# A change to a kernel

A Trainium2 kernel in Tile for eight cores. Each change is traced through the code before it is run; then its result is given, and at the end why.

## The inputs

From the reference program:

~~~python
D_MODEL = 1024
BATCH = 1
SEQ = 1024
DEPTH = 1
HEAD_DIM = 64
DIL_GROUPS = ((128, 1), (512, 4), (2048, 16))
N_GROUPS = 3
HEADS_PER_GROUP = 4
N_ATTN_HEADS = N_GROUPS * HEADS_PER_GROUP
ATTN_W = N_ATTN_HEADS * HEAD_DIM
ATTN_OUT_W = HEADS_PER_GROUP * HEAD_DIM
BLK = 128
SGU_CHUNK = 128
SGU_GROUPS = 4
SGU_W = 512
SGU_GROUP_W = SGU_W // SGU_GROUPS
N_BRANCH = 2
IN_W = 3 * ATTN_W + 2 * SGU_W + N_BRANCH * D_MODEL
MEM_LEN = 256
MEM_HEADS = 4
MEM_HEAD_DIM = 128
MEM_W = MEM_HEADS * MEM_HEAD_DIM
D_FF = -(-8 * D_MODEL // (3 * 256)) * 256
EPS = 1e-6
kernel_name = "hybrid_dilated_attn_sgu_gated_block"
_drawn_inputs = setup_float32
def setup_float32(seed: int = 0) -> dict:
    key = jax.random.key(0)
    ks = jax.random.split(key, 24)
    f32 = jnp.float32
    def nrm(k, shape, scale):
        return jax.random.normal(k, shape, f32) * scale
    def gain(k, shape):
        return 1.0 + 0.02 * jax.random.normal(k, shape, f32)
    L = DEPTH
    return {
        "x": nrm(ks[0], (BATCH, SEQ, D_MODEL), 1.0),
        "mem": nrm(ks[1], (BATCH, MEM_LEN, D_MODEL), 1.0),
        "g_mix": gain(ks[2], (L, D_MODEL)),
        "w_in": nrm(ks[3], (L, D_MODEL, IN_W), D_MODEL ** -0.5),
        "b_gate": nrm(ks[4], (L, N_BRANCH * D_MODEL), 0.1),
        "w_sgu_spatial": nrm(ks[5], (L, SGU_GROUPS, SGU_CHUNK, SGU_CHUNK), 0.5 * SGU_CHUNK ** -0.5),
        "b_sgu_spatial": 1.0 + nrm(ks[6], (L, SGU_GROUPS, SGU_CHUNK), 0.1),
        "g_sgu": gain(ks[7], (L, SGU_W)),
        "w_branch_attn": nrm(ks[8], (L, ATTN_OUT_W, D_MODEL), ATTN_OUT_W ** -0.5),
        "w_branch_sgu": nrm(ks[9], (L, SGU_W, D_MODEL), SGU_W ** -0.5),
        "w_out": nrm(ks[10], (L, D_MODEL, D_MODEL), D_MODEL ** -0.5),
        "g_cross": gain(ks[11], (L, D_MODEL)),
        "g_mem": gain(ks[12], (L, D_MODEL)),
        "w_q_cross": nrm(ks[13], (L, D_MODEL, MEM_W), D_MODEL ** -0.5),
        "w_kv_cross": nrm(ks[14], (L, D_MODEL, 2 * MEM_W), D_MODEL ** -0.5),
        "w_o_cross": nrm(ks[15], (L, MEM_W, D_MODEL), MEM_W ** -0.5),
        "g_ffn": gain(ks[16], (L, D_MODEL)),
        "w_gate_up": nrm(ks[17], (L, D_MODEL, 2 * D_FF), D_MODEL ** -0.5),
        "w_down": nrm(ks[18], (L, D_FF, D_MODEL), D_FF ** -0.5),
        "g_final": gain(ks[19], (D_MODEL,)),
    }
def setup_float32(seed=0):
    import zlib
    import numpy as np
    out = dict(_drawn_inputs(seed))
    spreads = {}
    factors = {'g_mix': 5.16,
     'b_gate': 3.449,
     'g_sgu': 8.0,
     'g_cross': 8.0,
     'g_mem': 8.0,
     'g_ffn': 11.137,
     'g_final': 8.031}
    for name, (base, spread) in spreads.items():
        noise = np.random.default_rng([zlib.crc32(name.encode()), seed]).standard_normal(out[name].shape)
        drawn = base * np.exp(spread * noise) if base else spread * noise
        out[name] = __import__('jax').numpy.asarray(drawn.astype(out[name].dtype))
    for name, factor in factors.items():
        out[name] = (out[name] * factor).astype(out[name].dtype)
    return out
def setup_inputs():
    return {k: jnp.asarray(v).astype(jnp.bfloat16) for k, v in setup_float32(0).items()}
~~~

## The kernel

This version passes the check below. Parts that the changes do not touch are left out, as marked.

~~~python
import math
import numpy as np
import ml_dtypes
import concourse.bass as bass
from concourse import mybir
from concourse.libnrt import PhysicalAddress
from concourse.replica_groups import logical_to_physical_core_id
from concourse.kernels.custom_comms.operand import get_peer_info
BF = mybir.dt.bfloat16
H = mybir.dt.float16
F32 = mybir.dt.float32
ACT = mybir.ActivationFunctionType
ALU = mybir.AluOpType
AX = mybir.AxisListType
G8 = [list(range(8))]
DIL = (1, 4, 16)
WIN = (128, 512, 2048)
EPS = 1e-6
NEG = -1e30
BLK = [(2, 3), (2, 2), (1, 2), (0, -1), (1, 1), (2, 1), (0, 0), (0, 1), (1, 0), (2, 0)]
FIRST = {0: 6, 1: 3, 2: 1, 3: 0}
def _slopes():
    def pow2(n):
        start = 2.0 ** (-8.0 / n)
        return [start ** (i + 1) for i in range(n)]
    s = pow2(8) + pow2(16)[0::2][:4]
    return np.array(sorted(s, reverse=True), dtype=np.float32).reshape(3, 4)
def _bias_table():
    sl = _slopes()
    out = np.zeros((8, 128, 10, 128), np.float32)
    i = np.arange(128)
    for core in range(8):
        p, h = core // 4, core % 4
        tq = 2 * i + p
        for b, (g, dlt) in enumerate(BLK):
            if g == 0 and dlt == -1:
                own = 2 * np.arange(64) + p
                oth = 2 * np.arange(64) + (1 - p)
                tk = np.concatenate([own, oth]) - 128
            elif g == 0:
                tk = 2 * i + (p if dlt == 0 else 1 - p)
            else:
                tk = 2 * i + p - 256 * dlt
            d = tq[:, None] - tk[None, :]
            ok = (d >= 0) & (d % DIL[g] == 0) & (d // DIL[g] <= WIN[g] // DIL[g])
            out[core, :, b, :] = np.where(ok, -sl[g, h] * d, NEG)
    return out
def _tril_mask():
    sp = np.concatenate([2 * np.arange(64) + 1, 2 * np.arange(64)])
    tp = np.concatenate([2 * np.arange(64), 2 * np.arange(64) + 1])
    return (tp[None, :] >= sp[:, None]).astype(np.float32)
def _phys(logical, node):
    return PhysicalAddress.from_phys(logical_to_physical_core_id(logical, node), node_id=node)
def input_shard_spec():
    return {"w_kv_cross": (None, None, ("core_a", "core_b", "hbm"))}
def kernel(tc, ins, outs):
    nc = tc.nc
    cst = np.zeros((128, 384), np.float32)
    cst[:, 0:128] = np.eye(128)
    cst[:, 128:256] = _tril_mask()
    cst[:, 256:384] = 1.0 / 128
    cst_d = nc.inline_tensor(cst.astype(np.float16), name="cst")
    bias_d = nc.inline_tensor(_bias_table().reshape(8, 128, 1280), name="biastab")
    ncd = nc.allow_non_contiguous_dma(reason="small vectors and permuted rows")
    ET = mybir.EngineType
    with ncd, tc.manual_schedule(engines={ET.PE, ET.Activation, ET.DVE, ET.SP}), tc.sbuf_pool(name="keep", bufs=1) as kp, tc.sbuf_pool(name="slots", bufs=1) as sp, \
            tc.psum_pool(name="psum", bufs=1) as ps:
        def slot(i, shape, name, dt=BF):
            return sp.tile(shape, dt, name=name, tag=f"s{i}", bufs=1)
        ident = kp.tile([128, 384], H, name="ident")
        eyeb = kp.tile([128, 128], BF, name="eyeb")
        gv = kp.tile([24, 128], BF, name="gv")
        gT = kp.tile([128, 24], F32, name="gT")
        bgh = kp.tile([128, 2], F32, name="bgh")
        bgl = kp.tile([128, 2], BF, name="bgl")
        gfb = kp.tile([128, 1024], BF, name="gfb")
        xo = kp.tile([128, 1024], BF, name="xo")
        xT = kp.tile([128, 8, 128], BF, name="xT")
        wba = kp.tile([128, 2, 1024], BF, name="wba")
        gr = kp.tile([128, 8, 2, 128], H, name="gr")
        uvr = kp.tile([128, 8, 128], H, name="uvr")
        yr = kp.tile([64, 8, 64], H, name="yr")
        kva = kp.tile([128, 8, 256], H, name="kva")
        mB = kp.tile([128, 8, 128], H, name="mB")
        kvs = kp.tile([128, 256], H, name="kvs")
        yT = kp.tile([64, 512], H, name="yT")
        y2 = kp.tile([128, 2, 128], H, name="y2")
        mA = kp.tile([128, 8, 128], H, name="mA")
        mg = kp.tile([128, 8, 128], H, name="mg")
        st = kp.tile([128, 64], F32, name="st")
        dum = kp.tile([128, 2], F32, name="dum")
        xs = [slot(i, [128, 4, 1024], f"xs{i}") for i in range(2)]
        aT = [slot(4 + i, [128, 8, 512], f"aT{i}", H) for i in range(2)]
        wbs = slot(6, [128, 4, 1024], "wbs")
        wout = [slot(7 + i, [128, 8, 512], f"wout{i}") for i in range(2)]
        wq = slot(9, [128, 8, 512], "wq")
        mem = kp.tile([128, 2, 1024], BF, name="mem")
        nc.sync.dma_start(out=ident[:], in_=cst_d[:, :])
        nc.sync.dma_start(out=mem[:], in_=ins["mem"][0].rearrange("(t p) d -> p t d", p=128))
        nhalf = kp.tile([128, 8], F32, name="nhalf")
        nc.gpsimd.memset(nhalf[:], -0.5)
        ones = kp.tile([128, 128], F32, name="ones")
        ones1 = kp.tile([1, 128], BF, name="ones1")
        nc.gpsimd.memset(ones1[:], 1.0)
        gfr = kp.tile([1, 1024], BF, name="gfr")
        onesh = kp.tile([128, 2], H, name="onesh")
# ... lines 107 to 110 left out
        def rsqrt(dst, ms, w=1):
            nc.gpsimd.tensor_scalar(out=dst, in0=ms, scalar1=EPS, scalar2=None, op0=ALU.add)
            nc.gpsimd.tensor_tensor(out=dst, in0=dst, in1=nhalf[:, 0:w], op=ALU.pow)
        with tc.sbuf_pool(name="pa", bufs=1) as pa, tc.sbuf_pool(name="pw", bufs=2) as pw:
            w1 = pa.tile([128, 8, 576], BF, name="w1")
            wuv = pa.tile([128, 8, 128], BF, name="wuv")
            wgl = pa.tile([128, 8, 256], BF, name="wgl")
            wkv = pa.tile([128, 8, 128], BF, name="wkv")
            gmv = pa.tile([128, 8], BF, name="gmv")
            gm = pa.tile([128, 8], F32, name="gm")
            mT = pa.tile([128, 8, 256], BF, name="mT")
            wkvg = pa.tile([128, 8, 128], H, name="wkvg")
            bias = pa.tile([128, 10, 128], F32, name="bias")
            qA = pa.tile([128, 512], H, name="qA")
            qC = pa.tile([128, 512], H, name="qC")
            kp0 = pa.tile([128, 1024], H, name="kp0")
            kp1 = pa.tile([128, 512], H, name="kp1")
            kp2 = pa.tile([128, 512], H, name="kp2")
            v0 = pa.tile([128, 12, 128], H, name="v0")
            v12 = pa.tile([128, 4, 2, 128], H, name="v12")
            uvs = pa.tile([128, 8, 128], H, name="uvs")
            gts = pa.tile([128, 8, 2, 128], H, name="gts")
            junk = pa.tile([128, 1024], BF, name="junk")
            junk2 = pa.tile([128, 1024], BF, name="junk2")
            rB = pa.tile([128, 512], F32, name="rB")
            gsb = pa.tile([128, 512], BF, name="gsb")
            bsb = pa.tile([1, 4, 128], BF, name="bsb")
            wsn = pa.tile([128, 4, 128], BF, name="wsn")
            wsp = pa.tile([128, 4, 128], BF, name="wsp")
            wsT = pa.tile([128, 4, 128], H, name="wsT")
            vn = pa.tile([128, 4, 128], H, name="vn")
            wsR = pa.tile([128, 4, 128], H, name="wsR")
            ys = pa.tile([128, 4, 128], H, name="ys")
            pid = nc.sync.partition_id()
            par = pid // 4
            hd = pid % 4
            xv = ins["x"][0].rearrange("(t i p) d -> i t p d", p=2, i=128)
            wi = ins["w_in"][0].rearrange("(k p) n -> p k n", p=128)
            def load_x(half):
                sel = par if half == 0 else 1 - par
                for t in range(4):
                    nc.sync.dma_start(out=xs[half][:, t, :],
                                      in_=xv[:, t, bass.ds(sel, 1), :].rearrange("i o d -> i (o d)"))
            wig = ins["w_in"][0][:, 0:2304].rearrange("(k p) (z h n) -> p k z h n", p=128, h=4, n=64)
            def load_w1(dst, zs, ks=slice(0, 8)):
                for i, z in enumerate(zs):
                    nc.sync.dma_start(out=w1[:, ks, dst + 64 * i:dst + 64 * i + 64],
                                      in_=wig[:, ks, z, bass.ds(hd, 1), :].rearrange("p k o n -> p k (o n)"))
            def load(dst, name):
                nc.sync.dma_start(out=dst, in_=ins[name][0].rearrange("(k p) n -> p k n", p=128))
            for i, n in enumerate(("g_mix", "g_cross", "g_ffn")):
                nc.scalar.dma_start(out=gv[8 * i:8 * i + 8, :], in_=ins[n][0].rearrange("(k p) -> k p", p=128))
            load_x(0)
            nc.scalar.dma_start(out=gfr[:], in_=ins["g_final"][:].unsqueeze(0))
            load_w1(0, (0, 1), slice(0, 4))
            load_w1(0, (0, 1), slice(4, 8))
            load_w1(128, (2, 5, 4, 3))
            load_x(1)
            nc.sync.dma_start(out=wuv[:], in_=wi[:, :, bass.ds(pid * 128 + 2304, 128)])
            load_w1(384, (6, 7, 8))
            nc.sync.dma_start(out=gmv[:], in_=ins["g_mem"][0].rearrange("(p k) -> p k", p=128))
            nc.sync.dma_start(out=bgl[:], in_=ins["b_gate"][0, bass.ds(pid * 256, 256)].rearrange("(k p) -> p k", p=128))
            nc.sync.dma_start(out=wkv[:], in_=ins["w_kv_cross"][0].rearrange("(p k) n -> p k n", p=128))
            nc.sync.dma_start(out=bias[:], in_=bias_d[bass.ds(pid, 1), :, :].rearrange("o p (b f) -> p (o b) f", b=10))
            nc.sync.dma_start(out=wgl[:], in_=wi[:, :, bass.ds(pid * 256 + 3328, 256)])
            wsv = ins["w_sgu_spatial"][0].rearrange("g (i p) s -> p i g s", p=2)
            for p in range(2):
                nc.sync.dma_start(out=wsn[64 * p:64 * p + 64, :, :], in_=wsv[p])
            nc.sync.dma_start(out=bsb[:].rearrange("p a b -> p (a b)"), in_=ins["b_sgu_spatial"][0].rearrange("g t -> (g t)").unsqueeze(0))
            nc.sync.dma_start(out=gsb[:], in_=ins["g_sgu"][0].unsqueeze(0).to_broadcast([128, 512]))
            load(wbs[:], "w_branch_sgu")
            load(wba[:], "w_branch_attn")
            xc = ins["x"][0].rearrange("(c i p) d -> i c p d", p=2, i=64)
            for p in range(2):
                nc.sync.dma_start(out=xo[64 * p:64 * p + 64, :],
                                  in_=xc[:, bass.ds(pid, 1), p, :].rearrange("i o d -> i (o d)"))
            nc.vector.memset(junk2[:], 0.0)
            wps = ps.tile([128, 512], F32, name="mm", tag="w", bufs=4)
            for _ in range(8):
                nc.tensor.matmul(wps[:], lhsT=junk2[:, 0:128], rhs=junk2[:, 0:512], start=True, stop=True)
            nc.vector.tensor_copy(eyeb[:], ident[:, 0:128])
            def vectors():
                gps = ps.tile([128, 24], BF, name="gps", tag="w", bufs=4)
                nc.tensor.transpose(gps[:], gv[:], eyeb[0:24, 0:24])
                nc.vector.tensor_copy(gT[:], gps[:])
# ... lines 196 to 200 left out
            def stats_x(half):
                for t in range(4 - half):
                    c = 4 * half + t
                    nc.scalar.activation(out=junk[:], in_=xs[half][:, t, :], func=ACT.Square, scale=1.0 / 32, accum_out=st[:, c:c + 1])
            xn = slot(2, [128, 4, 1024], "xn", H)
            def norm_x():
                rsqrt(st[:, 12:16], st[:, 4:8], 4)
                for t in range(4):
                    nc.vector.tensor_scalar(out=xn[:, t, :], in0=xs[1][:, t, :], scalar1=st[:, 12 + t:13 + t], scalar2=None, op0=ALU.mult)
            xt2 = {}
            def trans_x(half):
                dt = H if half else BF
                big = ps.tile([128, 6, 512], dt, name="xt", tag="q4", bufs=1)
                small = xt2[0] if half == 0 else ps.tile([128, 2, 512], dt, name="xt2", tag="w", bufs=4)
                xsrc, eye = (xn, ident[:, 0:128]) if half else (xs[0], eyeb[:])
                for t in range(4):
                    if half == 0 and t == 2:
                        vectors()
                    for k in range(8):
                        dst = big[:, k] if k < 6 else small[:, k - 6]
                        nc.tensor.transpose(dst[:, t * 128:(t + 1) * 128], xsrc[:, t, k * 128:(k + 1) * 128], eye)
                for k in range(8):
                    dst = aT[half][:, k, :]
                    if k < 6:
                        nc.vector.tensor_scalar(out=dst, in0=big[:, k], scalar1=gT[:, k:k + 1], scalar2=None, op0=ALU.mult)
                    else:
                        nc.scalar.activation(out=dst, in_=small[:, k - 6], func=ACT.Copy, scale=gT[:, k:k + 1])
            def bcast_r():
                rsqrt(st[:, 8:12], st[:, 0:4], 4)
                diag = pw.tile([128, 512], F32, name="tmp")
                nc.vector.tensor_tensor(out=diag[:].rearrange("p (a b) -> p a b", a=4), in0=ident[:, 0:128].unsqueeze(1).to_broadcast([128, 4, 128]),
                                        in1=st[:, 8:12].unsqueeze(2).to_broadcast([128, 4, 128]), op=ALU.mult)
                o = ps.tile([128, 512], F32, name="mm", tag="w", bufs=4)
                nc.tensor.matmul(o[:], lhsT=ones[:], rhs=diag[:], start=True, stop=True)
                nc.scalar.copy(rB[:], o[:])
            def mulr(dst, o, p0, p1, scale=1.0):
                nc.vector.scalar_tensor_tensor(out=dst, in0=o[p0:p1, :], scalar=scale, in1=rB[p0:p1, :], op0=ALU.mult, op1=ALU.mult)
            def mmT(w, c0, half):
                o = ps.tile([128, 512], F32, name="mm", tag="w", bufs=4)
                for k in range(8):
                    nc.tensor.matmul(o[:], lhsT=w[:, k, c0:c0 + 128], rhs=aT[half][:, k, :], start=(k == 0), stop=(k == 7))
                return o
            def uv(half):
                o = mmT(wuv, 0, half)
                tmp = o
                if half == 0:
                    tmp = pw.tile([128, 512], F32, name="tmp")
                    mulr(tmp[:], o, 0, 128)
                nc.scalar.activation(out=uvs[:, :, half * 64:(half + 1) * 64], in_=tmp[:].rearrange("p (s f) -> p s f", s=8), func=ACT.Gelu_apprx_tanh)
            def own_v(t2):
                o = ps.tile([128, 2, 192], F32, name="mm", tag="w", bufs=4)
                for t in range(2):
                    for k in range(8):
                        nc.tensor.matmul(o[:, t, :], lhsT=aT[0][:, k, (2 * t2 + t) * 128:(2 * t2 + t + 1) * 128], rhs=w1[:, k, 384:576],
                                         start=(k == 0), stop=(k == 7))
                for t in range(2):
                    tt = 2 * t2 + t
                    r = st[:, 8 + tt:9 + tt]
                    for d, a, rr in ((v12[:, tt, :, 0:64], o[:, t, 64:192].rearrange("p (a b) -> p a b", a=2), r), (v0[:, tt, 0:64], o[:, t, 0:64], r),
                                     (v0[0:64, 8 + tt, 0:64], o[64:128, t, 0:64], r[64:128])):
                        if t2 == 0:
                            nc.vector.tensor_scalar(out=d, in0=a, scalar1=rr, scalar2=None, op0=ALU.mult)
                        else:
                            nc.scalar.activation(out=d, in_=a, func=ACT.Copy, scale=rr)
            def mem_stats():
                for t in range(2):
                    nc.scalar.activation(out=junk[:], in_=mem[:, t, :], func=ACT.Square, scale=1.0 / 32, accum_out=st[:, 16 + t:17 + t])
                rsqrt(st[:, 18:20], st[:, 16:18], 2)
            def mem_weights():
                nc.gpsimd.tensor_copy(gm[:], gmv[:])
                for k in range(8):
                    nc.vector.tensor_scalar(out=wkvg[:, k, :], in0=wkv[:, k, :], scalar1=gm[:, k:k + 1], scalar2=None, op0=ALU.mult)
            def mem_trans():
                for k4 in range(2):
                    tp = ps.tile([128, 4, 256], BF, name="mm", tag="w", bufs=4)
                    if k4 == 0:
                        xt2[0] = ps.tile([128, 2, 512], BF, name="xt2", tag="w", bufs=4)
                    for k in range(4):
                        for t in range(2):
                            nc.tensor.transpose(tp[:, k, t * 128:(t + 1) * 128], mem[:, t, 4 * k4 + k::8], eyeb[:])
                    nc.vector.tensor_copy(mT[:, 4 * k4:4 * k4 + 4, :], tp[:])
            def mem_kv():
                o = ps.tile([128, 2, 128], F32, name="mm", tag="w", bufs=4)
                for t in range(2):
                    for k in range(8):
                        nc.tensor.matmul(o[:, t, :], lhsT=mT[:, k, t * 128:(t + 1) * 128], rhs=wkvg[:, k, :], start=(k == 0), stop=(k == 7))
                for t in range(2):
                    nc.scalar.activation(out=kvs[:, t * 128:(t + 1) * 128], in_=o[:, t, :], func=ACT.Copy, scale=st[:, 18 + t:19 + t])
                with tc.collective(replica_groups=G8, shared_outs=[kva[:]], sems=1, stream="kv") as cc:
                    (recv,) = cc.sems
                    inc = cc.remote_dma_broadcast_einops(kva[:], kvs[:], remote_sem=recv, repeat="R p f -> S p R f")
                    cc.wait_inc(recv, inc, acquire=[kva[:]])
            mem_trans()
            for n in range(2):
                o = ps.tile([128, 512], F32, name="gfp", tag="w", bufs=4)
# ... lines 296 to 305 left out
            nc.vector.tensor_tensor_reduce(out=junk2[:], in0=xs[1][:, 3, :], in1=xs[1][:, 3, :], scale=1.0 / 1024, scalar=0.0,
                                           op0=ALU.mult, op1=ALU.add, accum_out=st[:, 7:8])
            stats_x(1)
            o = mmT(w1, 256, 0)
# ... lines 310 to 312 left out
            mem_stats()
            uv(0)
            own_v(0)
            trans_x(1)
            own_v(1)
            mem_weights()
            uv(1)
            nc.scalar.copy(wout[0][0:1, 0, 0:2], dum[0:1, 0:2])
            nc.scalar.activation(out=dum[:, 1:2], in_=dum[:, 0:1], func=ACT.Exp)
            with tc.collective(replica_groups=G8, shared_outs=[uvr[:]], sems=1, stream="uv") as cc:
                (recv,) = cc.sems
                inc = cc.remote_dma_broadcast_einops(uvr[:], uvs[:], remote_sem=recv, rearrange="R p S f -> S p R f")
                cc.wait_inc(recv, inc, acquire=[uvr[:]])
            o = mmT(w1, 320, 1)
            nc.scalar.copy(kp0[0:64, 512:1024], o[0:64, :])
            vT = pw.tile([128, 512], H, name="tmp")
            nc.scalar.copy(vT[64:128, :], o[64:128, :])
            mem_kv()
            o = ps.tile([128, 4, 64], H, name="mm", tag="w", bufs=4)
            for t in range(4):
                nc.tensor.transpose(o[:, t, :], vT[64:128, t * 128:(t + 1) * 128], ident[64:128, 64:128])
            nc.vector.tensor_copy(v0[:, 4:8, 0:64], o[:])
            nc.vector.tensor_copy(v0[64:128, 8:12, 0:64], o[64:128])
            Ps, PTs = {}, {}
            def scores(*js):
                big = ps.tile([128, 16, 128], F32, name="sc", tag="q4", bufs=1)
                scs = [big[:, 6:16] if j == 0 else big[:, 0:10] for j in js]
                for j, sc in zip(js, scs):
                    scores_mm(j, sc)
                for j, sc in zip(js, scs):
                    soft(j, sc)
            def scores_mm(j, sc):
                f = FIRST[j]
                for b in range(f, 10):
                    g, dl = BLK[b]
                    if g == 0:
                        c = 2 * j - 1
                        if dl == -1:
                            rhs = kp0[:].rearrange("p (q n) -> p q n", q=2)[:, :, c * 64:(c + 1) * 64]
                        else:
                            rhs = kp0[:, dl * 512 + j * 128:dl * 512 + (j + 1) * 128]
                        lhs = qA
                    elif g == 1:
                        rhs, lhs = kp1[:, (j - dl) * 128:(j - dl + 1) * 128], qA
                    else:
                        rhs, lhs = kp2[:, (j - dl) * 128:(j - dl + 1) * 128], qC
                    nc.tensor.matmul(sc[:, b, :], lhsT=lhs[:, j * 128:(j + 1) * 128], rhs=rhs, start=True, stop=True)
            def soft(j, sc):
                f = FIRST[j]
                S = pw.tile([128, 10, 128], F32, name="S")
                nc.vector.tensor_tensor_reduce(out=S[:, f:, :], in0=sc[:, f:, :], in1=bias[:, f:, :], scale=-1.0, scalar=3e38,
                                               op0=ALU.add, op1=ALU.min, accum_out=st[:, 20 + j:21 + j])
                P = pw.tile([128, 10, 128], H, name="P", bufs=4)
                nc.scalar.activation(out=P[:, f:, :], in_=S[:, f:, :], func=ACT.Exp, bias=st[:, 20 + j:21 + j], scale=-1.0,
                                     accum_out=st[:, 24 + j:25 + j])
                Ps[j] = P
            def normP(j):
                f = FIRST[j]
                nc.vector.reciprocal(st[:, 28 + j:29 + j], st[:, 24 + j:25 + j])
                nc.vector.tensor_scalar(out=Ps[j][:, f:, :], in0=Ps[j][:, f:, :], scalar1=st[:, 28 + j:29 + j], scalar2=None, op0=ALU.mult)
            def transP(j):
                f = FIRST[j]
                PT = pw.tile([128, 10, 128], H, name="PT")
                for lo, hi in ((f, 5), (max(5, f), 10)):
                    if hi <= lo:
                        continue
                    tp = ps.tile([128, 5, 128], H, name="tp", tag="w", bufs=4)
                    for b in range(lo, hi):
                        nc.tensor.transpose(tp[:, b - lo, :], Ps[j][:, b, :], ident[:, 0:128])
                    if lo < 5 or j == 0:
                        nc.vector.tensor_copy(PT[:, lo:hi, :], tp[:, 0:hi - lo, :])
                    else:
                        nc.scalar.copy(PT[:, lo:hi, :], tp[:, 0:hi - lo, :])
                PTs[j] = PT
            def pv(j):
                f = FIRST[j]
                yp = ps.tile([128, 128], F32, name="mm", tag="w", bufs=4)
                for b in range(f, 10):
                    g, dl = BLK[b]
                    if g == 0:
                        lhs = v0[:, (7 if dl == -1 else 4 * dl) + j, :]
                    elif g == 1:
                        lhs = v12[:, j - dl, 0, :]
                    else:
                        lhs = v12[:, j - dl, 1, :]
                    nc.tensor.matmul(yp[:], lhsT=lhs, rhs=PTs[j][:, b, :], start=(b == f), stop=(b == 9))
                nc.vector.tensor_copy(yT[:, j * 128:(j + 1) * 128], yp[0:64, :])
            def gate_mm(m, half):
                return mmT(wgl, m * 128, half)
            def gate_ev(o, m, half):
                tmp = o
                if half == 0:
                    tmp = pw.tile([128, 512], F32, name="tmp")
                    mulr(tmp[:], o, 0, 128)
                nc.scalar.activation(out=gts[:, :, m, half * 64:(half + 1) * 64], in_=tmp[:].rearrange("p (s f) -> p s f", s=8),
                                     func=ACT.Tanh, bias=bgh[:, m:m + 1], scale=0.5)
            def gate(m, half):
                gate_ev(gate_mm(m, half), m, half)
            def send_gates():
                with tc.collective(replica_groups=G8, shared_outs=[gr[:]], sems=1, stream="gate") as cc:
                    (recv,) = cc.sems
                    inc = cc.remote_dma_broadcast_einops(gr[:].rearrange("p r m f -> p r (m f)"), gts[:].rearrange("p r m f -> p r (m f)"),
                                                         remote_sem=recv, rearrange="R p S f -> S p R f")
                    cc.wait_inc(recv, inc, acquire=[gr[:]])
            def spatial_w():
                tp = ps.tile([128, 4, 128], BF, name="mm", tag="w", bufs=4)
                for g in range(4):
                    nc.tensor.transpose(tp[:, g, :], wsp[:, g, :], eyeb[:])
                nc.vector.tensor_tensor(out=wsT[:], in0=tp[:], in1=ident[:, 128:256].unsqueeze(1).to_broadcast([128, 4, 128]), op=ALU.mult)
# ... lines 422 to 428 left out
            def sgu_norm():
                vp = ps.tile([128, 4, 128], H, name="mm", tag="w", bufs=4)
                for g in range(4):
                    nc.tensor.transpose(vp[:, g, :], uvr[:, 4 + g, :], ident[:, 0:128])
                nc.scalar.activation(out=junk[:, 0:512], in_=vp[:].rearrange("p a b -> p (a b)"), func=ACT.Square, scale=512 ** -0.5, accum_out=st[:, 32:33])
                vps_.append(vp)
                rsqrt(st[:, 33:34], st[:, 32:33])
            vps_ = []
            def sgu_v():
                vp = vps_[0]
                nc.vector.tensor_tensor(out=vn[:].rearrange("p a b -> p (a b)"), in0=vp[:].rearrange("p a b -> p (a b)"), in1=gsb[:], op=ALU.mult)
            def sgu_scale():
                nc.vector.tensor_scalar(out=wsR[:], in0=wsT[:], scalar1=st[:, 33:34], scalar2=None, op0=ALU.mult)
            def sgu_mix():
                mix = ps.tile([128, 512], F32, name="mm", tag="w", bufs=4)
                nc.tensor.matmul(mix[:], lhsT=ones1[:], rhs=gfr[:, 0:512], start=True, stop=False)
                for g in range(4):
                    nc.tensor.matmul(mix[:, g * 128:(g + 1) * 128], lhsT=vn[:, g, :], rhs=wsR[:, g, :], start=False, stop=(g == 3))
                mixs.append(mix)
            mixs = []
            def sgu_out():
                nc.vector.tensor_tensor(out=ys[:].rearrange("p a b -> p (a b)"), in0=mixs[0][:], in1=uvr[:, 0:4, :].rearrange("p a b -> p (a b)"), op=ALU.mult)
            def branch_b(hf):
                o = ps.tile([128, 4, 128], F32, name="mm", tag="w", bufs=4)
                for m in range(4):
                    for kk in range(4):
                        nc.tensor.matmul(o[:, m, :], lhsT=wbs[:, kk, (hf * 4 + m) * 128:(hf * 4 + m + 1) * 128], rhs=ys[:, kk, :], start=(kk == 0), stop=(kk == 3))
                return o
            def branch_b_ev(o, hf):
                for p in range(2):
                    nc.vector.scalar_tensor_tensor(out=mB[:, hf * 4:hf * 4 + 4, p * 64:(p + 1) * 64],
                                                   in0=g1[:, hf * 4:hf * 4 + 4, (1 - p) * 64:(2 - p) * 64], scalar=1.0,
                                                   in1=o[:, :, p * 64:(p + 1) * 64], op0=ALU.add, op1=ALU.mult)
            wov = ins["w_out"][0].rearrange("(k p) n -> p k n", p=128)
            for n in range(2):
                nc.sync.dma_start(out=wout[n][:], in_=wov[:, :, n * 512:(n + 1) * 512])
            load(wq[:], "w_q_cross")
            wo = slot(0, [128, 4, 1024], "wo")
            load(wo[:], "w_o_cross")
            scores(3)
            spatial_w()
            nc.vector.tensor_scalar(out=bgh[:], in0=bgl[:], scalar1=0.5, scalar2=None, op0=ALU.mult)
            gate(0, 0)
            normP(3)
            sgu_norm()
            scores(2)
            sgu_v()
            gate(0, 1)
            transP(3)
            normP(2)
            scores(1, 0)
            w_early = [slot(2 + i, [128, 8, 2, 256], f"gu{i}") for i in range(2)]
            nc.vector.memset(w_early[0][0:1, 0:1, 0:1, 0:1], 0.0)
            gate(1, 0)
            sgu_scale()
            pv(3)
            transP(2)
            sgu_mix()
            normP(1)
            normP(0)
            sgu_out()
            wqs = slot(1, [128, 8, 512], "wqs", H)
            def scale_q(ks):
                for k in ks:
                    nc.vector.tensor_scalar(out=wqs[:, k, :], in0=wq[:, k, :], scalar1=gT[:, 8 + k:9 + k], scalar2=None, op0=ALU.mult)
            scale_q(range(2))
            o = gate_mm(1, 1)
            gate_ev(o, 1, 1)
            send_gates()
            transP(1)
            transP(0)
            pv(2)
            pv(1)
            pv(0)
            with tc.collective(replica_groups=G8, shared_outs=[yr[:]], sems=1, stream="y") as cc:
                (recv,) = cc.sems
                inc = cc.remote_dma_broadcast_einops(yr[:], yT[:].rearrange("p (s f) -> p s f", s=8), remote_sem=recv,
                                                     rearrange="R p S f -> S p R f")
                cc.wait_inc(recv, inc, acquire=[yr[:]])
            nc.vector.memset(w_early[0][0:1, 0:1, 1:2, 0:1], 0.0)
            scale_q(range(2, 5))
            bps = [branch_b(0)]
            tp = ps.tile([128, 8, 128], BF, name="xop", tag="w", bufs=4)
            for j in range(8):
                nc.tensor.transpose(tp[:, j, :], xo[:, j * 128:(j + 1) * 128], eyeb[:])
            for hh in range(2):
                eng = nc.scalar.copy if hh else nc.vector.tensor_copy
                eng(y2[64 * hh:64 * hh + 64, :, :].rearrange("d a (p f) -> d a p f", p=2),
                    yr[:].rearrange("d (p a b) f -> d b a p f", p=2, b=2)[:, hh])
            nc.scalar.copy(xT[:], tp[:])
            for hf in range(2):
                if hf:
                    bps.append(branch_b(1))
                branch_b_ev(bps[hf], hf)
                o = ps.tile([128, 4, 128], F32, name="mm", tag="w", bufs=4)
                for m in range(4):
                    for kk in range(2):
                        nc.tensor.matmul(o[:, m, :], lhsT=wba[:, kk, (hf * 4 + m) * 128:(hf * 4 + m + 1) * 128], rhs=y2[:, kk, :], start=(kk == 0), stop=(kk == 1))
                sl = slice(hf * 4, hf * 4 + 4)
                nc.vector.scalar_tensor_tensor(out=mA[:, sl, :], in0=g0[:, sl, :], scalar=1.0, in1=o[:], op0=ALU.add, op1=ALU.mult)
                nc.vector.tensor_tensor(out=mg[:, sl, :], in0=mA[:, sl, :], in1=mB[:, sl, :], op=ALU.add)
            scale_q(range(5, 8))
            vps = ps.tile([128, 4, 256], H, name="vps", tag="w", bufs=4)
            for h in range(4):
                for m2 in range(2):
                    nc.tensor.transpose(vps[:, h, m2 * 128:(m2 + 1) * 128], kva[:, h, m2 * 128:(m2 + 1) * 128], ident[:, 0:128])
        wgu = ins["w_gate_up"][0].rearrange("(k p) n -> p k n", p=128)
        wdv = ins["w_down"][0].rearrange("(k p) n -> p k n", p=128)
        gu, dn = [], []
        def load_gu(c, w):
            for z in range(2):
                nc.sync.dma_start(out=w[:, :, z, :], in_=wgu[:, :, z * 2816 + c * 256:z * 2816 + (c + 1) * 256])
            gu.append(w)
        for c, sl in enumerate((2, 3, 4, 5, 9, 6, 7, 8, 1, 0)):
            w = w_early[c] if c < 2 else slot(sl, [128, 8, 2, 256], f"gu{c}")
            load_gu(c, w)
        with tc.sbuf_pool(name="pb", bufs=1) as pb, tc.sbuf_pool(name="pf", bufs=3) as pf:
            def bank(name):
                return ps.tile([128, 512], F32, name=name, tag="w", bufs=4)
            load_gu(10, pb.tile([128, 8, 2, 256], BF, name="gu10"))
            for c in range(2):
                dn.append(pb.tile([128, 4, 1024], BF, name=f"dn{c}"))
            for c, sl in enumerate((2, 3, 4, 5)):
                dn.append(slot(sl, [128, 4, 1024], f"dn{c + 2}"))
            for c in range(6):
                n = 4 if c < 5 else 2
                nc.sync.dma_start(out=dn[c][:, 0:n, :], in_=wdv[:, 4 * c:4 * c + n, :])
            wt = []
            def warm(n):
                if not wt:
                    wt.append(ps.tile([128, 384], F32, name="q4", tag="q4", bufs=1))
                for _ in range(n):
                    nc.tensor.matmul(wt[0][:], lhsT=ident[:, 0:128], rhs=ident[:], start=True, stop=True)
            Km = pb.tile([128, 4, 256], H, name="Km")
            junk = pb.tile([128, 1024], BF, name="junkb")
            cT = pb.tile([128, 8, 128], H, name="cT")
            cq = pb.tile([128, 8, 128], H, name="cq")
            for n in range(2):
                if n == 0:
                    o = ps.tile([128, 4, 512], F32, name="q4", tag="q4", bufs=1)[:, :, 0:128]
                    order = [(k, m) for q in range(2) for m in range(4) for k in range(4 * q, 4 * q + 4)]
                else:
                    order = [(k, m) for m in range(4) for k in range(8)]
                    os = [ps.tile([128, 2, 128], F32, name="h1p", tag="w", bufs=4) for _ in range(2)]
                for k, m in order:
                    nc.tensor.matmul(os[m // 2][:, m % 2, :] if n else o[:, m, :], lhsT=wout[n][:, k, m * 128:(m + 1) * 128], rhs=mg[:, k, :], start=(k == 0), stop=(k == 7))
                if n == 0:
                    nc.vector.scalar_tensor_tensor(out=cT[:, 0:4, :], in0=o[:], scalar=0.5, in1=xT[:, 0:4, :], op0=ALU.mult, op1=ALU.add)
                    nc.scalar.activation(out=cq[:, 0:4, :], in_=cT[:, 0:4, :], func=ACT.Square, scale=1.0 / 32)
                    nc.scalar.copy(Km[:], vps[:])
                else:
                    for z in range(2):
                        ks = slice(4 + 2 * z, 6 + 2 * z)
                        nc.vector.scalar_tensor_tensor(out=cT[:, ks, :], in0=os[z][:], scalar=0.5, in1=xT[:, ks, :], op0=ALU.mult, op1=ALU.add)
                        nc.scalar.activation(out=cq[:, ks, :], in_=cT[:, ks, :], func=ACT.Square, scale=1.0 / 32)
            qT = pb.tile([128, 4, 128], H, name="qT")
            Pc = pb.tile([128, 4, 256], H, name="Pc")
            PcT = pb.tile([128, 4, 2, 128], H, name="PcT")
            oT = pb.tile([128, 4, 128], H, name="oT")
            def mem_pv(h, copy=nc.vector.tensor_copy):
                o = ps.tile([128, 128], F32, name="op", tag="w", bufs=4)
                for m2 in range(2):
                    nc.tensor.matmul(o[:], lhsT=kva[:, 4 + h, m2 * 128:(m2 + 1) * 128], rhs=PcT[:, h, m2, :], start=(m2 == 0), stop=(m2 == 1))
                copy(oT[:, h, :], o[:])
            q2 = ps.tile([128, 128], F32, name="q4", tag="q4", bufs=1)
            q0, q1, q3, ms_ = (ps.tile([128, 128], F32, name="q13", tag="w", bufs=4) for _ in range(4))
            qps = [q0[:], q1[:], q2[:], q3[:]]
            ms = ms_[:, 0:1]
            def q_mm(ks, h):
                for k in ks:
                    nc.tensor.matmul(qps[h], lhsT=wqs[:, k, h * 128:(h + 1) * 128], rhs=cT[:, k, :], start=(k == 0), stop=(k == 7))
            def ms_mm(ks):
                for k in ks:
                    nc.tensor.matmul(ms, lhsT=cq[:, k, :], rhs=onesh[:, 0:1], start=(k == 0), stop=(k == 7))
            q_mm(range(4), 0)
# ... lines 604 to 606 left out
            def q_copy(h):
                if h % 2:
                    nc.scalar.copy(qT[:, h, :], qps[h])
                else:
                    nc.vector.tensor_copy(qT[:, h, :], qps[h])
            def mem_sc(h):
                o = ps.tile([128, 256], F32, name="scp", tag="w", bufs=4)
                nc.tensor.matmul(o[:], lhsT=qT[:, h, :], rhs=Km[:, h, :], start=True, stop=True)
                scs.append(o)
            def mem_max(h):
                nc.vector.tensor_reduce(out=st[:, 40 + h:41 + h], in_=scs[h][:], axis=AX.X, op=ALU.max)
                nc.vector.tensor_scalar(out=st[:, 44 + h:45 + h], in0=st[:, 40 + h:41 + h], scalar1=st[:, 36:37], scalar2=-1.0,
                                        op0=ALU.mult, op1=ALU.mult)
            q_mm(range(4, 8), 0)
            q_copy(0)
            ms_mm(range(4, 8))
            nc.vector.tensor_scalar(out=st[:, 34:35], in0=ms, scalar1=EPS, scalar2=128.0, op0=ALU.add, op1=ALU.mult)
            nc.gpsimd.tensor_tensor(out=st[:, 36:37], in0=st[:, 34:35], in1=nhalf[:, 0:1], op=ALU.pow)
            q_mm(range(4, 8), 1)
# ... lines 626 to 628 left out
            q_copy(2)
            mem_sc(1)
            q_mm(range(8), 3)
            q_copy(3)
            mem_sc(2)
            mem_sc(3)
            warm(10)
            tps = {}
            def mem_exp(h):
                nc.scalar.activation(out=Pc[:, h, :], in_=scs[h][:], func=ACT.Exp, bias=st[:, 44 + h:45 + h], scale=st[:, 36:37],
                                     accum_out=st[:, 48 + h:49 + h])
            def mem_rec(h):
                nc.vector.reciprocal(st[:, 52 + h:53 + h], st[:, 48 + h:49 + h])
            def mem_norm_p(h):
                nc.vector.tensor_scalar(out=Pc[:, h, :], in0=Pc[:, h, :], scalar1=st[:, 52 + h:53 + h], scalar2=None, op0=ALU.mult)
            def mem_tr(h):
                tps[h] = ps.tile([128, 2, 128], H, name="tpx", tag="w", bufs=4)
                for m2 in range(2):
                    nc.tensor.transpose(tps[h][:, m2, :], Pc[:, h, m2 * 128:(m2 + 1) * 128], ident[:, 0:128])
            def mem_copy(h, copy=nc.vector.tensor_copy):
                copy(PcT[:, h], tps[h][:])
# ... lines 650 to 658 left out
            mem_copy(0)
            warm(1)
            mem_tr(1)
            mem_norm_p(2)
# ... lines 663 to 673 left out
            h2T = pb.tile([128, 8, 128], H, name="h2T")
            fT = pb.tile([128, 8, 128], H, name="fT")
            for n in range(2):
                if n == 0:
                    o = ps.tile([128, 4, 512], F32, name="q4", tag="q4", bufs=1)[:, :, 0:128]
                    order = [(h, m) for h in range(4) for m in range(4)]
                else:
                    o = ps.tile([128, 4, 128], F32, name="h2p", tag="w", bufs=4)
                    order = [(h, m) for m in range(4) for h in range(4)]
                for i, (h, m) in enumerate(order):
                    if n == 0 and i == 4:
                        mem_pv(3)
                    nc.tensor.matmul(o[:, m, :], lhsT=wo[:, h, (4 * n + m) * 128:(4 * n + m + 1) * 128], rhs=oT[:, h, :], start=(h == 0), stop=(h == 3))
# ... lines 687 to 699 left out
            hq = pb.tile([128, 8, 128], H, name="hq")
            rb2 = pb.tile([128, 128], F32, name="rb2")
            dr = pb.tile([128, 128], F32, name="dr")
            def h2_rows():
                for n in range(2):
                    nc.scalar.activation(out=hq[:, 4 * n:4 * n + 4, :], in_=h2T[:, 4 * n:4 * n + 4, :], func=ACT.Square, scale=1.0 / 32)
                o = ps.tile([128, 1], F32, name="ms2", tag="w", bufs=4)
                for k in range(8):
                    nc.tensor.matmul(o[:], lhsT=hq[:, k, :], rhs=onesh[:, 0:1], start=(k == 0), stop=(k == 7))
                nc.vector.tensor_scalar(out=st[:, 56:57], in0=o[:], scalar1=EPS, scalar2=None, op0=ALU.add)
                nc.gpsimd.tensor_tensor(out=st[:, 58:59], in0=st[:, 56:57], in1=nhalf[:, 0:1], op=ALU.pow)
                nc.vector.tensor_scalar(out=dr[:], in0=ident[:, 0:128], scalar1=st[:, 58:59], scalar2=None, op0=ALU.mult)
            def h2_norm():
                o = ps.tile([128, 128], F32, name="rbp", tag="w", bufs=4)
                nc.tensor.matmul(o[:], lhsT=ones[:], rhs=dr[:], start=True, stop=True)
                nc.vector.tensor_copy(rb2[:], o[:])
            hid = pb.tile([128, 22, 128], H, name="hid")
            gups = {}
            def gate_up(c):
                if c == 0:
                    o = ps.tile([128, 4, 512], F32, name="q4", tag="q4", bufs=1)[:, :, 0:128]
                    order = [(k, i) for k in range(8) for i in range(4)]
                else:
                    o = ps.tile([128, 4, 128], F32, name="gup", tag="w", bufs=4)
                    order = [(k, i) for i in range(4) for k in range(8)]
                for k, i in order:
                    nc.tensor.matmul(o[:, i, :], lhsT=gu[c][:, k, i // 2, (i % 2) * 128:(i % 2) * 128 + 128], rhs=fT[:, k, :], start=(k == 0), stop=(k == 7))
                gups[c] = o
            def hidden(c):
                t = pf.tile([128, 4, 128], F32, name="gun")
                nc.vector.tensor_tensor(out=t[:], in0=gups[c][:], in1=rb2[:].unsqueeze(1).to_broadcast([128, 4, 128]), op=ALU.mult)
                sg = pf.tile([128, 2, 128], F32, name="sg")
                nc.scalar.activation(out=sg[:], in_=t[:, 0:2], func=ACT.Silu)
                nc.vector.tensor_tensor(out=hid[:, 2 * c:2 * c + 2, :], in0=t[:, 2:4], in1=sg[:], op=ALU.mult)
# ... lines 734 to 743 left out
            h3g = pb.tile([128, 1024], H, name="h3g")
            of = pb.tile([128, 1024], BF, name="of")
            every = pb.tile([128, 8, 1024], BF, name="every")
            cols = (slice(0, 512), slice(512, 768), slice(768, 1024))
            op = [ps.tile([128, c.stop - c.start], F32, name="h3p", tag="w", bufs=4) for c in cols]
            nc.scalar.activation(out=dum[:, 1:2], in_=dum[:, 0:1], func=ACT.Sqrt)
            def down(n, ks):
                for k in ks:
                    nc.tensor.matmul(op[n][:], lhsT=hid[:, k, :], rhs=dn[k // 4][:, k % 4, cols[n]], start=(k == 0), stop=(k == 21))
# ... lines 753 to 795 left out
~~~

## The check

Each version is built for the chip and then run in the instruction-level simulator with its race detector on. The run must end, and the outputs must be finite and agree with the reference within bounds. A version can fail by a data race, a semaphore race, a deadlock, NaN or inf, wrong values, a read of memory that it has not written, or a refusal by the build. The simulator fills memory that was never written with NaN and refuses most reads of bytes that still belong to an earlier tile. Tile gives a tile its slot at its first write; tiles of one tag take their slots in the order in which the code first writes them, while other ready work may be reordered; a deadlock over slots is found when the kernel is built. The race detector takes semaphore waits and drains, with what follows from them, as order. Queue order serves between TensorE's matmuls and transposes, except in the row-tile case below; on another engine it does not order a compute instruction's write after an earlier compute instruction's read, whatever the distance. It also counts as data races, when nothing orders them, two engines on one PSUM bank and 32-partition quadrant, reads included; two matmuls from different row tiles of one tiling mode into one bank and quadrant; and two Pool instructions in which different Q7 cores both read or both write the same 16 partitions, the cores being counted from each operand's start partition. A wait on an engine's compute instruction covers its earlier compute instructions. Most reads of SBUF or PSUM bytes last written under another tensor's name are refused, padding included.

## Change 1, to the kernel above

~~~diff
--- before.py
+++ after.py
@@ -25,12 +25,10 @@
         return [start ** (i + 1) for i in range(n)]
     s = pow2(8) + pow2(16)[0::2][:4]
     return np.array(sorted(s, reverse=True), dtype=np.float32).reshape(3, 4)
-def _bias_table():
-    sl = _slopes()
-    out = np.zeros((8, 128, 10, 128), np.float32)
+def _distance_table():
+    out = np.zeros((2, 128, 10, 128), np.float16)
     i = np.arange(128)
-    for core in range(8):
-        p, h = core // 4, core % 4
+    for p in range(2):
         tq = 2 * i + p
         for b, (g, dlt) in enumerate(BLK):
             if g == 0 and dlt == -1:
@@ -43,7 +41,7 @@
                 tk = 2 * i + p - 256 * dlt
             d = tq[:, None] - tk[None, :]
             ok = (d >= 0) & (d % DIL[g] == 0) & (d // DIL[g] <= WIN[g] // DIL[g])
-            out[core, :, b, :] = np.where(ok, -sl[g, h] * d, NEG)
+            out[p, :, b, :] = np.where(ok, d, np.inf)
     return out
 def _tril_mask():
     sp = np.concatenate([2 * np.arange(64) + 1, 2 * np.arange(64)])
@@ -55,19 +53,19 @@
     return {"w_kv_cross": (None, None, ("core_a", "core_b", "hbm"))}
 def kernel(tc, ins, outs):
     nc = tc.nc
-    cst = np.zeros((128, 384), np.float32)
+    cst = np.zeros((128, 256), np.float32)
     cst[:, 0:128] = np.eye(128)
     cst[:, 128:256] = _tril_mask()
-    cst[:, 256:384] = 1.0 / 128
     cst_d = nc.inline_tensor(cst.astype(np.float16), name="cst")
-    bias_d = nc.inline_tensor(_bias_table().reshape(8, 128, 1280), name="biastab")
+    dist_d = nc.inline_tensor(_distance_table().reshape(2, 128, 1280), name="disttab")
+    slope_d = nc.inline_tensor(np.ascontiguousarray(np.broadcast_to(-_slopes().T[:, None, :], (4, 128, 3))), name="slopetab")
     ncd = nc.allow_non_contiguous_dma(reason="small vectors and permuted rows")
     ET = mybir.EngineType
     with ncd, tc.manual_schedule(engines={ET.PE, ET.Activation, ET.DVE, ET.SP}), tc.sbuf_pool(name="keep", bufs=1) as kp, tc.sbuf_pool(name="slots", bufs=1) as sp, \
             tc.psum_pool(name="psum", bufs=1) as ps:
         def slot(i, shape, name, dt=BF):
             return sp.tile(shape, dt, name=name, tag=f"s{i}", bufs=1)
-        ident = kp.tile([128, 384], H, name="ident")
+        ident = kp.tile([128, 256], H, name="ident")
         eyeb = kp.tile([128, 128], BF, name="eyeb")
         gv = kp.tile([24, 128], BF, name="gv")
         gT = kp.tile([128, 24], F32, name="gT")
@@ -92,7 +90,9 @@
         xs = [slot(i, [128, 4, 1024], f"xs{i}") for i in range(2)]
         aT = [slot(4 + i, [128, 8, 512], f"aT{i}", H) for i in range(2)]
         wbs = slot(6, [128, 4, 1024], "wbs")
-        wout = [slot(7 + i, [128, 8, 512], f"wout{i}") for i in range(2)]
+        wout = [slot(7, [128, 8, 512], "wout0")]
+        dist = slot(8, [128, 10, 128], "dist", H)
+        slope = kp.tile([128, 3], F32, name="slope")
         wq = slot(9, [128, 8, 512], "wq")
         mem = kp.tile([128, 2, 1024], BF, name="mem")
         nc.sync.dma_start(out=ident[:], in_=cst_d[:, :])
@@ -171,7 +171,8 @@
             nc.sync.dma_start(out=gmv[:], in_=ins["g_mem"][0].rearrange("(p k) -> p k", p=128))
             nc.sync.dma_start(out=bgl[:], in_=ins["b_gate"][0, bass.ds(pid * 256, 256)].rearrange("(k p) -> p k", p=128))
             nc.sync.dma_start(out=wkv[:], in_=ins["w_kv_cross"][0].rearrange("(p k) n -> p k n", p=128))
-            nc.sync.dma_start(out=bias[:], in_=bias_d[bass.ds(pid, 1), :, :].rearrange("o p (b f) -> p (o b) f", b=10))
+            nc.sync.dma_start(out=dist[:], in_=dist_d[bass.ds(par, 1), :, :].rearrange("o p (b f) -> p (o b) f", b=10))
+            nc.sync.dma_start(out=slope[:], in_=slope_d[bass.ds(hd, 1), :, :].rearrange("o p g -> (o p) g"))
             nc.sync.dma_start(out=wgl[:], in_=wi[:, :, bass.ds(pid * 256 + 3328, 256)])
             wsv = ins["w_sgu_spatial"][0].rearrange("g (i p) s -> p i g s", p=2)
             for p in range(2):
@@ -316,6 +317,13 @@
             trans_x(1)
             own_v(1)
             mem_weights()
+            for b, (g, _) in enumerate(BLK):
+                b0 = b
+                while b0 and BLK[b0 - 1][0] == g:
+                    b0 -= 1
+                if b == 9 or BLK[b + 1][0] != g:
+                    nc.vector.tensor_scalar(out=bias[:, b0:b + 1, :], in0=dist[:, b0:b + 1, :], scalar1=slope[:, g:g + 1], scalar2=NEG, op0=ALU.mult, op1=ALU.max)
+            wout.append(slot(8, [128, 8, 512], "wout1"))
             uv(1)
             nc.scalar.copy(wout[0][0:1, 0, 0:2], dum[0:1, 0:2])
             nc.scalar.activation(out=dum[:, 1:2], in_=dum[:, 0:1], func=ACT.Exp)
@@ -478,7 +486,7 @@
             normP(2)
             scores(1, 0)
             w_early = [slot(2 + i, [128, 8, 2, 256], f"gu{i}") for i in range(2)]
-            nc.vector.memset(w_early[0][0:1, 0:1, 0:1, 0:1], 0.0)
+            nc.vector.memset(w_early[0][0:1, 0:1, 0:2, 0:1], 0.0)
             gate(1, 0)
             sgu_scale()
             pv(3)
@@ -496,6 +504,7 @@
             gate_ev(o, 1, 1)
             send_gates()
             transP(1)
+            nc.vector.memset(w_early[0][0:1, 2:3, 1:2, 0:1], 0.0)
             transP(0)
             pv(2)
             pv(1)
@@ -505,7 +514,7 @@
                 inc = cc.remote_dma_broadcast_einops(yr[:], yT[:].rearrange("p (s f) -> p s f", s=8), remote_sem=recv,
                                                      rearrange="R p S f -> S p R f")
                 cc.wait_inc(recv, inc, acquire=[yr[:]])
-            nc.vector.memset(w_early[0][0:1, 0:1, 1:2, 0:1], 0.0)
+            nc.vector.memset(w_early[0][0:1, 4:5, 1:2, 0:1], 0.0)
             scale_q(range(2, 5))
             bps = [branch_b(0)]
             tp = ps.tile([128, 8, 128], BF, name="xop", tag="w", bufs=4)
@@ -536,8 +545,8 @@
         wdv = ins["w_down"][0].rearrange("(k p) n -> p k n", p=128)
         gu, dn = [], []
         def load_gu(c, w):
-            for z in range(2):
-                nc.sync.dma_start(out=w[:, :, z, :], in_=wgu[:, :, z * 2816 + c * 256:z * 2816 + (c + 1) * 256])
+            for z, ks in ((0, slice(0, 8)), (1, slice(0, 2)), (1, slice(2, 4)), (1, slice(4, 8))) if c == 0 else ((0, slice(0, 8)), (1, slice(0, 8))):
+                nc.sync.dma_start(out=w[:, ks, z, :], in_=wgu[:, ks, z * 2816 + c * 256:z * 2816 + (c + 1) * 256])
             gu.append(w)
         for c, sl in enumerate((2, 3, 4, 5, 9, 6, 7, 8, 1, 0)):
             w = w_early[c] if c < 2 else slot(sl, [128, 8, 2, 256], f"gu{c}")
@@ -556,7 +565,7 @@
             wt = []
             def warm(n):
                 if not wt:
-                    wt.append(ps.tile([128, 384], F32, name="q4", tag="q4", bufs=1))
+                    wt.append(ps.tile([128, 256], F32, name="q4", tag="q4", bufs=1))
                 for _ in range(n):
                     nc.tensor.matmul(wt[0][:], lhsT=ident[:, 0:128], rhs=ident[:], start=True, stop=True)
             Km = pb.tile([128, 4, 256], H, name="Km")
@@ -632,7 +641,7 @@
             q_copy(3)
             mem_sc(2)
             mem_sc(3)
-            warm(10)
+            warm(15)
             tps = {}
             def mem_exp(h):
                 nc.scalar.activation(out=Pc[:, h, :], in_=scs[h][:], func=ACT.Exp, bias=st[:, 44 + h:45 + h], scale=st[:, 36:37],
~~~

### Trace

1. The diff, hunk by hunk.
 - `_distance_table` replaces `_bias_table`: a (2,128,10,128) fp16 table that holds d, or inf where masked.
 - `cst`, `ident` go from 384 to 256 columns. New inline tables are `dist_d` [2,128,1280] fp16 and `slope_d` [4,128,3] fp32.
 - `dist` takes tag s8. `wout` starts with only slot 7; `slope` is a [128,3] fp32 keep tile.
 - The `bias` DMA becomes two DMAs, indexed by `par` and `hd`.
 - A DVE loop after `mem_weights()` writes `bias`; then `wout.append(slot(8, ...))`.
 - Three memsets on `w_early[0]`: k=0 with z=0:2, k=2 with z=1, k=4 with z=1.
 - `load_gu` splits chunk 0 into four DMAs.
 - The `warm` tile becomes 256 wide; `warm(10)` becomes `warm(15)`.

2. Are the table values the same? Before, core c used p=c//4, h=c%4 and stored `-sl[g, h] * d`. Now `par = pid // 4` picks the distance and `hd = pid % 4` picks the slope row. `_slopes()` is (3,4), so `-_slopes().T[:,None,:]` is (4,1,3), broadcast to (4,128,3), and column g of row hd is -sl[g,hd]. The largest d is for (2,3): tq up to 255+768 = 1023. fp16 holds every integer to 2048 exactly, and no unmasked d exceeds 1023. The fp32 product is therefore the old bias.

3. Does the loop cover all ten blocks? The g sequence of BLK is 2,2,1,0,1,2,0,0,1,2.
 - b=0: the next g is 2, so nothing is emitted.
 - b=1: b0 steps back to 0 and the next g is 1, so it emits 0:2 with slope column 2.
 - b=2, 3, 4, 5 each emit one block with columns 1, 0, 1, 2.
 - b=6 skips; b=7 emits 6:8 with column 0.
 - b=8 emits with column 1. For b=9, `b == 9` short-circuits before `BLK[10]`; it emits 9:10 with column 2.
 Eight instructions write blocks 0..9 once each. `soft` reads `bias[:, f:, :]`, all written.

4. Is the operand form legal? Input is SBUF fp16, output SBUF fp32, scalar1 a [128,1] fp32 AP, scalar2 an immediate. `mem_max` already pairs an AP scalar1 with the immediate -1.0. The Trainium skill says VectorE computes in FP32 internally and a scalar operand may be a constant or a [P,1] operand, so the mix closes.

5. Does the inf spoil anything? A masked entry is inf in `dist`. It is multiplied by a slope that is strictly negative and nonzero (the smallest magnitude is about 2^-8), giving -inf, never inf·0 = NaN. `op1=ALU.max` with NEG returns -1e30, the old mask. `dist` has no other reader in the printed lines, so no instruction writes inf as a computed result. The only stored inf is the constant moved into `dist` by DMA. Whether a finiteness check would object to an inf moved by DMA is not shown; the risk stays open.

6. Slot s8. `dist` needs 10·128·2 = 2560 B per partition; `wout1` and `gu7` need 8192 B. First writes on the tag come in order: the `dist` DMA, the `wout[1]` DMA, the `gu7` DMA. The `wout[n]` loads are in the later `for n in range(2)` loop, after `wout.append`, so the list has two entries there. Every printed earlier use is `wout[0]`.

7. Can the new slot wait close a cycle? On SP, the `wout[1]` DMA waits for the last DVE read of `dist`. Those eight DVE instructions need the `dist` and `slope` DMAs, issued on SP well before, and follow `mem_weights()`, which needs `wkv` and `gmv`, also earlier on SP. `trans_x(1)` and `own_v(1)` need x and w1, earlier too. Nothing in that printed chain waits on an SP instruction behind `wout[1]`. No cycle. The DVE read of `dist` against the DMA overwrite is a slot release that Tile orders with a semaphore, and `bias` written and then read on DVE is a tracked dependency.

8. DMA shapes. `dist[:]` is [128,10,128], with the source as `p (o b) f`, o=1: matches. `slope[:]` is [128,3], with the source as `(o p) g`, o=1: 128 by 3. The merged size-one dynamic axis has the same kind as `p k (o n)` in `load_w1`.

9. The narrower `ident`. Printed uses are 0:128, 128:256, `[64:128, 64:128]`, and `rhs=ident[:]` in `warm`. No printed line reads 256:384. The left-out lines, which fill `ones` and `onesh`, cannot be judged. `warm` writes a [128,256] fp32 tile, 1024 B, within one bank, and its rhs is now 256 columns, so the shapes agree. Fifteen repeats only lengthen a TensorE run on a tile whose result nobody reads; the accumulation flags are start and stop on each.

10. Space. `ident` gives back 256 B in `keep`; `slope` takes 12 B plus padding. `dist` fits inside s8. The total does not grow.

11. `w_early[0]`. The first memset `[0:1,0:1,0:2,0:1]` is the first write of that tile in s2 after `xn`, whose readers ended with `trans_x(1)`. The second and third touch k=2 and k=4 at z=1. The `load_gu` DMAs for c=0 cover z=0 with k 0:8, then z=1 with 0:2, 2:4, 4:8: all 16 blocks, no overlap. Each memset byte is overwritten by a later DMA, a tracked write after write. No memset comes after its DMA in code order, so no weight is zeroed. On SP, the z=1, 4:8 DMA waits for the third memset on DVE, which follows the y collective's code. The SP loads that this DVE stretch needs, such as `wq`, were all issued earlier on SP. No cycle. Other chunks keep two DMAs over k 0:8.

12. Weighing. Values, coverage, shapes, slot order and queue order all close on printed lines. The riskiest new access is the reuse of s8 by `wout1` after `dist`, closed by the code order of the DVE loop before the `wout[n]` DMA. The remaining doubt is the stored inf, which `op1=ALU.max` with NEG turns into -1e30 before anything else uses it. The forecast is a pass.

Verdict before the run: it passes the check (chance of passing: 70 in 100).

### Result

The version produced NaN or inf.

~~~text
concourse.bass_interp.WorkerFailure: Worker process crashed during simulation: 1 (exit code 1), 2 (exit code 1), 3 (exit code 1), 4 (exit code 1), 5 (exit code 1), 6 (exit code 1), 7 (exit code 1), 8 (exit code 1)
Worker 1 raised bass_rust.NonfiniteError: disttab has 123584 nonfinite elements, 75.4296875%
(The other workers' errors are in this exception's `raised`, and on stderr.)
~~~

## Trying a fix

Step 5 left this risk open: the inf stored in `disttab`. The DMA reads one parity, 128·1280 = 163840 elements; 40256 are unmasked, leaving the message's 123584 (75.4296875%). The mask must be finite yet large after the slope multiply, so units of 1/16384 give fp16 the range.

~~~diff
--- before.py
+++ after.py
@@ -42,5 +42,5 @@
             d = tq[:, None] - tk[None, :]
             ok = (d >= 0) & (d % DIL[g] == 0) & (d // DIL[g] <= WIN[g] // DIL[g])
-            out[p, :, b, :] = np.where(ok, d, np.inf)
+            out[p, :, b, :] = np.where(ok, d / 16384.0, 65504.0)
     return out
 def _tril_mask():
@@ -59,5 +59,5 @@
     cst_d = nc.inline_tensor(cst.astype(np.float16), name="cst")
     dist_d = nc.inline_tensor(_distance_table().reshape(2, 128, 1280), name="disttab")
-    slope_d = nc.inline_tensor(np.ascontiguousarray(np.broadcast_to(-_slopes().T[:, None, :], (4, 128, 3))), name="slopetab")
+    slope_d = nc.inline_tensor(np.ascontiguousarray(np.broadcast_to(np.float32(-16384.0) * _slopes().T[:, None, :], (4, 128, 3))), name="slopetab")
     ncd = nc.allow_non_contiguous_dma(reason="small vectors and permuted rows")
     ET = mybir.EngineType
~~~

Distances 1 to 1023 over 16384 are normal fp16 values and exact; the power of two cancels in the slope, so real biases are unchanged. Masked ones become at most about -4.2e6 at slope 2^-8, and each row keeps its unmasked d = 0, so Exp still gives zero. Shapes and space stay. The remaining risk is a second fault hidden by the early stop, such as the slot reuse. Chance of passing: 87 in 100.

The patched version passed the check.

The run confirms that finite fp16 entries end the failure and that the outputs stay within bounds; the patched version was not run on a chip. The two edits were tested only together. The patch ends the refusal and adds no order. It only quiets the check: by the arithmetic below, the stored inf would also have given a finite bias with the same real entries, so the patch removes no wrong value that a chip would have met. It gives up the exact -1e30 mask: with no product below about -7.6e8, `op1=ALU.max` with `NEG` no longer changes a value, so a mask depends on those products staying large.

## Why change 1 failed

The rule that decides the case is that an inf in constant data fails the run when that data is read, even if a later instruction clamps it. It comes from the message and the stated check ("NaN or inf"), not from a skill page. Before the change, the mask in the table was the finite fp32 constant `NEG`.

On the failing version's arithmetic, inf times a nonzero negative slope is -inf, and max with -1e30 gives -1e30. On a chip this would by that arithmetic give the intended bias (not run), and only the checker objects.

The trace in hindsight. Step 5 met the fault and then let it go: "Whether a finiteness check would object to an inf moved by DMA is not shown; the risk stays open." The check's own words list "NaN or inf" as a failure without sparing constants. Both parity slices of the table hold the inf, so every core meets it on every schedule. Step 12 then takes the masking instruction downstream to settle the matter: `op1=ALU.max` "turns into -1e30 before anything else uses it". The DMA moves the inf before that.

Step 2's largest d is wrong, though its conclusion stands: in block (2,3) `tq` and `tk` share p, so d is at most 254 + 768 = 1022, and the largest unmasked d, a multiple of 16, is 1008. That slip does not bear on the failure. Steps 3 and 5 hold in what decides the repair: every block gets its slope column, and the smallest slope magnitude is 2^-8.

To carry over. When a change puts inf or NaN into a constant table as a sentinel, check it against the simulator's finiteness rule at the load, not only against the arithmetic that later clamps it.
